# A change to a kernel

A Trainium2 kernel in raw Bass. Each change is traced through the code before it is run; then its result is given, and at the end why.

## The inputs

From the reference program:

~~~python
D_MODEL = 1024
BATCH = 1
SEQ = 256
DEPTH = 2
D_MIX = D_MODEL
D_RG = D_MIX // 2
RG_BLOCKS = 8
RG_BLOCK_W = D_RG // RG_BLOCKS
CONV_W = 4
RG_C = 8.0
GLA_HEADS = 4
GLA_VD = D_MIX - D_RG
GLA_KD = GLA_VD // 2
GLA_DK = GLA_KD // GLA_HEADS
GLA_DV = GLA_VD // GLA_HEADS
GLA_RANK = 16
GLA_TAU = 16.0
GLA_CHUNK = 64
D_IN = 2 * D_RG + 2 * GLA_KD + 2 * GLA_VD + GLA_RANK
D_FF = 2816
N_EXPERTS = 8
TOP_K = 2
N_DENSE = (DEPTH + 1) // 2
N_MOE = DEPTH // 2
EPS = 1e-6
DEPTH_2 = 1
GRID_W = 64
CTX_LEN = 256
HEAD_DIM = 64
A_HEADS = 4
R_HEADS = 4
R_DK = 64
R_DV = 128
A_QK = A_HEADS * 2 * HEAD_DIM
A_V = A_HEADS * 2 * HEAD_DIM
R_QK = R_HEADS * R_DK
R_V = R_HEADS * R_DV
D_IN_2 = 2 * A_QK + A_V + 2 * R_QK + 2 * R_V
D_MIX_2 = A_V + R_V
Q_BLOCK = 128
RET_CHUNK = 128
ROPE_BASE = 10000.0
N_EXPERTS_2 = 64
N_GROUPS = 8
TOPK_GROUPS = 4
TOP_K_2 = 8
D_EXPERT = D_MODEL // 4
D_SHARED = D_MODEL // 4
ROUTED_SCALE = 2.5
MOE_BLOCK = 128
NORM_EPS = 1e-6
_drawn_inputs = setup_inputs
def setup_inputs(seed=0):
    out = dict(first_inputs(seed))
    for name, value in second_inputs(seed + 1).items():
        if name != "x":
            out[name + "_2"] = value
    return out
def setup_inputs(seed=0):
    import zlib
    import numpy as np
    out = dict(_drawn_inputs(seed))
    spreads = {}
    factors = {'rg_ba': 31.975,
     'rg_bx': 6.36,
     'lambda_q2_2': 3.128,
     'lambda_k2_2': 8.0,
     'dattn_norm_g_2': 3.303,
     'ret_norm_g_2': 3.69}
    for name, (base, spread) in spreads.items():
        noise = np.random.default_rng([zlib.crc32(name.encode()), seed]).standard_normal(out[name].shape)
        drawn = base * np.exp(spread * noise) if base else spread * noise
        out[name] = __import__('jax').numpy.asarray(drawn.astype(out[name].dtype))
    for name, factor in factors.items():
        out[name] = (out[name] * factor).astype(out[name].dtype)
    return out
~~~

## The kernel

This version passes the check below. Parts that the changes do not touch are left out, as marked.

~~~python
from contextlib import ExitStack
import concourse.bass as bass
from concourse import mybir
F32 = mybir.dt.float32
U32 = mybir.dt.uint32
ALU = mybir.AluOpType
ACT = mybir.ActivationFunctionType
AX = mybir.AxisListType.X
P = 128
T = 256
TT = T // P
D = 1024
KD = D // P
CW = 256
RING = 9
# ... lines 16 to 18 left out
LAYERS = 2
RG = 512
CH = 64
NCH = T // CH
FF = 2816
# ... lines 24 to 30 stand in the diff
    0, 128, 256, 512, 768, 1024, 1152, 1408, 1664, 1668)
C_SU = C_IOTA + T
C_N = C_SU + P
V_ADAB, V_G1, V_G2 = 0, 48, 56
V_CONVW, V_CONVB, V_BA, V_BX, V_LAM, V_BG, V_GLAG, V_EXTRA = 64, 80, 84, 88, 92, 96, 98, 99
V_ROWS = 107
W_DG, W_RG, W_FG, W_C, W_CC = 64, 65, 66, 74, 82
# ... lines 38 to 72 left out
def build(nc, A, cst, rel, out):
    with ExitStack() as ctx:
        def sb(name, shape, dt=F32):
            return ctx.enter_context(nc.sbuf_tensor(name, shape, dt))
        sems = {}
        def sem(name):
            if name not in sems:
                sems[name] = ctx.enter_context(nc.semaphore(name))
            return sems[name]
        SLOT = KD * CW
        arena = sb("arena", [P, RING * SLOT + 11264 + 3 * 2048])
        TMP = arena[:, RING * SLOT:RING * SLOT + 11264]
        o3 = RING * SLOT + 11264
        mixf, Dretf, sqf = (arena[:, o3 + 2048 * n:o3 + 2048 * (n + 1)] for n in range(3))
        mixT = mixf.rearrange("p (k t) -> p k t", k=KD)
        Dret = Dretf.rearrange("p (h t) -> p h t", h=HEADS)
        sq = sqf.rearrange("p (k t) -> p k t", k=KD)
# ... lines 90 to 93 left out
        C = sb("C", [P, C_N])
        VT = sb("VT", [P, 3, P])
        VN = sb("VN", [P, 3, P])
        rstd = sb("rstd", [P, T])
        ffn_s = sb("ffn_s", [P, 2, T])
        ffn_a = sb("ffn_a", [P, 2, T])
# ... lines 100 to 110 left out
        meta = sb("meta", [P, 6, E2], mybir.dt.int32)
        ident = C[:, C_ID:C_ID + P]
        B = [ctx.enter_context(nc.psum_tensor(f"B{i}", [P, 512], F32)) for i in range(8)]
# ... lines 114 to 155 left out
        rope_t = ffn_a[:, :, :].rearrange("p b t -> p (b t)")
        heT = hflat[:, 2048:4096]
        Pe = ffn_g[:, 0:2, :]
        y1 = TMP[:, 0:KD * (A1 + T)].rearrange("p (k s) -> p k s", k=KD)
        w1s = TMP[:, 6144:6144 + 2 * (A1 + T)].rearrange("p (a s) -> p a s", a=TT)
        o2 = PAIR_SLOTS * SLOT
        first_round = dict(name="pair", P=ffn_g[:, 2, :], W=ffn_g[:, 3, :], heT=hflat[:, 2048:3072],
                           s=ffn_s[:, 0, :], a=ffn_a[:, 0, :], aw=ffn_g[:, 0:2, :].rearrange("p s t -> p (s t)"),
                           Y=hflat[:, 3072:4096])
        more_round = dict(name="more", P=arena[:, o2:o2 + 256], W=arena[:, o2 + 256:o2 + 512],
                          heT=arena[:, o2 + 512:o2 + 1536], s=ffn_s[:, 1, :], a=ffn_a[:, 1, :],
                          aw=arena[:, o2 + 1536:o2 + 2048], Y=arena[:, o2 + 2048:o2 + 3072])
        RT = TMP[:, 8192:]
        rank = rank_t[:, :, :]
        gts = small[:, 512:640].rearrange("p (a e) -> p a e", a=TT)
        msk = RT[:, 2304:2304 + 2 * E2].rearrange("p (a e) -> p a e", a=TT)
# ... lines 172 to 177 stand in the diff
        WIN2 = [1536, 1792, 2048, 2304, 512, 768, 1024, 1280, 0, 256, 2560, 2816]
        stream, uses, last_in = [], [0] * (RING + BESIDE), [None] * (RING + BESIDE)
        n_plain, next_slot, beside = [0], [0], range(RING, RING + BESIDE)
        def add(what, release, slot=None):
            if slot is None:
# ... lines 183 to 196 left out
        marks, base, tile0 = {}, {}, [0]
# ... lines 198 to 267 left out
        def ffn_weights(ph, s):
# ... lines 269 to 275 left out
            else:
                w1, w3, w2, c = A["exp_w1_2"][0][s], A["exp_w3_2"][0][s], A["exp_w2_2"][0][s], 0
# ... lines 278 to 281 left out
            return v1[:, :, bass.ts(c, CW)], v3[:, :, bass.ts(c, CW)], v2_[c]
        def slot_view(n):
            return arena[:, stream[n]["slot"] * SLOT:(stream[n]["slot"] + 1) * SLOT]
        def piece(n):
            return slot_view(n).rearrange("p (k f) -> p k f", k=KD)
        def piece_down(n):
            return slot_view(n).rearrange("p (k f) -> p k f", k=2)
        def arrived(eng, n, later=0):
            eng.wait_ge(piece_sem[stream[n]["slot"]], (later + stream[n]["use"]) * 16)
        def uses_per_expert(n):
            return 4 if stream[n]["slot"] < 6 else 3
# ... lines 293 to 298 stand in the diff
                p = stream[n]
                if p["free"] is not None:
                    name, value = p["free"]
                    sp.wait_ge(sem(name), value)
                if isinstance(p["what"], tuple):
                    ph, s, part = p["what"]
                    if ph == "f2":
                        s, part = 2 * s + part % 2, part // 2
                    dst = piece_down(n) if part == 2 else piece(n)
                    src = ffn_weights(ph, (s // STEPS1, s % STEPS1) if ph == "f1" else s)[part]
                else:
                    dst, src = piece(n), p["what"]
                sp.dma_start(dst, src).then_inc(piece_sem[p["slot"]], 16)
            def load_loop(ph, count, step):
                n0 = marks[ph][0]
                tiles = 2 * step(0, 0)[1]
                pieces = tiles // 2 * 3
                for n in range(n0, n0 + pieces):
                    load(n)
                with sp.Fori(1, count) as i:
                    for n in range(n0 + pieces, n0 + 2 * pieces):
                        name, value = stream[n]["free"]
                        sp.wait_ge(sem(name), i * tiles + (value - tiles))
                        part = (n - n0) % 3
# ... lines 323 to 328 stand in the diff
            for n in range(marks["win2"][0], marks["end"][0]):
                load(n)
            with sp.Fori(1, PAIRS // 2) as i:
                for n in range(marks["f2"][0], marks["end"][0]):
                    name, value = stream[n]["release"]
                    sp.wait_ge(sem(name), (i - 1) * 2 + value)
                    _, p, q = stream[n]["what"]
                    sp.dma_start(piece(n) if q < 4 else piece_down(n), ffn_weights("f2", i * 4 + (2 * p + q % 2))[q // 2])\
                      .then_inc(piece_sem[stream[n]["slot"]], 16)
            sp.wait_ge(sem("out_tile"), 2)
            sp.dma_start(out.rearrange("b (a p) d -> p (b a) d", p=P),
                         hflat[:, 0:2048].rearrange("p (a d) -> p a d", a=TT)).then_inc(sem("stored"), 16)
            sp.wait_ge(sem("stored"), 16)
        XN, CN = TMP[:, 0:2048], TMP[:, 2048:4096]
        @block.gpsimd
        def _(pool):
# ... lines 345 to 370 stand in the diff
            for k, name in enumerate(("lambda_q1_2", "lambda_k1_2", "lambda_q2_2", "lambda_k2_2")):
                pool.dma_start(small[:, 256 + 64 * k:320 + 64 * k],
                               A[name][0:1, :].to_broadcast([P, 64])).then_inc(sem("vec_in"), 16)
            def layer_weights(l):
                s = sem("small_w_in")
                pool.dma_start(wf[:], A["w_in"][l].rearrange("(k p) f -> p k f", p=P)[:, :, 2560:2576]).then_inc(s, 16)
                pool.dma_start(wg2[:], A["gla_wg2"][l]).then_inc(s, 16)
                for bd, name in ((wa_bd, "rg_wa"), (wx_bd, "rg_wx")):
                    for half in range(2):
                        src = A[name][l].rearrange("(c b) d e -> b d c e", b=2)[half]
                        pool.dma_start(bd[64 * half:64 * half + 64, :, 64 * half:64 * half + 64],
                                       src).then_inc(s, 16)
            pool.wait_ge(sem("pool_zero"), 2)
            layer_weights(0)
            pool.dma_start(router[:, :, 0:8], A["router_w"][0].rearrange("(k p) f -> p k f", p=P)).then_inc(sem("router_in"), 16)
# ... lines 386 to 388 left out
            pool.dma_start(router[:], A["router_w_2"][0].rearrange("(k p) f -> p k f", p=P)).then_inc(sem("router_in"), 16)
            pool.dma_start(small[:, 192:256], A["router_bias_2"][0:1, :].to_broadcast([P, 64])).then_inc(sem("router_in"), 16)
        def by_class(eng, c, body):
            for k, width in enumerate(CLASSES):
                with eng.If(c == k):
                    body(width)
        def load_meta(eng, row, e, most, least=0):
            return eng.value_load(meta[0:1, row, bass.ds(e, 1)], min_val=least, max_val=most)
        def further_rounds(eng, p, body):
            some = load_meta(eng, 0, p, 1)
            with eng.If(some == 1):
                for r in (3, 2):
                    flag = load_meta(eng, r, p, 1)
                    with eng.If(flag == 1):
                        body(load_meta(eng, 2 + r, p, 3 * PAIRS, 1), r)
                body(load_meta(eng, 1, p, 3 * PAIRS, 1), 1)
        def each_pair(eng, pair):
            pair(0, 0, 0, first=True)
            with eng.Fori(0, PAIRS // 2 - 1) as i:
# ... lines 408 to 414 stand in the diff
            def transpose_in(src, half):
                for k in range(KD):
                    last = nc.tensor.transpose(B[2 * half + k // 4][:, (k % 4) * P:(k % 4 + 1) * P],
                                               src[:, k * P:(k + 1) * P], ident)
                last.then_inc(sem("xin_ready"), 1)
            def ada_unit(n):
                name, u = units[n]
                pe.wait_ge(sem("ada_used"), unit_pieces_before(n + 1))
                for i in range(2):
                    for m in range(2):
                        o = 64 + 48 * i + 2 * u + m if name == "ada2" else 2 * (2 * u + i) + m
                        last = mm(B[7][:, o:o + 1], ffn_g[:, 2 * (n % 2) + i, m * P:(m + 1) * P], ones[:, 0:1],
# ... lines 427 to 434 stand in the diff
                arrived(pe, n)
                w = piece(n)
                for m in range(2):
                    dst = B[bank[m]][:, 0:width] if width > T else B[bank][:, m * T:(m + 1) * T]
                    for k in range(KD):
                        last = mm(dst, w[:, k, m * P:(m + 1) * P], rhs[:, k, 0:width],
                                  start=(k == 0), stop=(k == KD - 1))
                last.then_inc(sem("plain_used"), 1)
            def project_nat(n, bank, lhs):
                arrived(pe, n)
                w = piece(n)
                for a in range(len(lhs)):
                    for k in range(KD):
                        last = mm(B[bank[a // 2]][:, (a % 2) * CW:(a % 2 + 1) * CW], lhs[a](k), w[:, k, :],
                                  start=(k == 0), stop=(k == KD - 1))
                last.then_inc(sem("plain_used"), 1)
            def out_proj(name, banks, release):
                n0 = marks[name][0]
# ... lines 453 to 462 left out
            def mixer1(l):
# ... lines 464 to 468 left out
                n0 = marks[f"win{l}"][0]
# ... lines 470 to 515 left out
                for h in range(HEADS):
                    rows = slice(64 * (h % 2), 64 * (h % 2) + 64)
# ... lines 518 to 529 left out
                for b in range(2):
                    pe.wait_ge(sem("gla_sq_ready"), 2 * l + b + 1)
                    mm(B[b][:, :], ones[:], sqf[:, b * 512:(b + 1) * 512], start=True, stop=True).then_inc(sem("gla_ss_ready"), 1)
# ... lines 533 to 556 left out
            def up_tile(n, m, rhs, width, later=None, bank=4):
# ... lines 558 to 564 left out
                last.then_inc(sem("h_ready"), 1)
            def down_tile(n, m, a_value, width, first, last_tile, later=None):
                pe.wait_ge(sem("a_ready"), a_value)
# ... lines 568 to 570 left out
                for d in range(KD):
                    o = d * width
                    last = mm(B[o // 512][:, o % 512:o % 512 + width], w[:, m, d * P:(d + 1) * P],
                              ffn_a[:, m, 0:width], start=(first and o % 512 == 0), stop=last_tile,
                              skip_group_check=True)
                last.then_inc(sem("down_done"), 1)
            def dense(ph):
                starts, t0 = step_at[ph], base[ph]
# ... lines 579 to 581 left out
                for f in range(tiles):
# ... lines 583 to 587 left out
                    down_tile(starts[f // 2], f % 2, t0 + f + 1, T, f == 0, f + 1 == tiles)
# ... lines 589 to 591 left out
            def gather(g0, e, width):
                pe.wait_ge(sem("Pe_ready"), e + (g0 + 1))
                for half in range(2):
                    if width == 256 and half == 1:
                        pe.wait_ge(sem("heT_ready"), e * 2 + (2 * g0 + 1))
                    for kk in range(4):
                        k = 4 * half + kk
                        o = (half * 512 if width <= P else 0) + kk * width
                        for a in range(TT):
# ... lines 601 to 614 stand in the diff
                            later = lambda n: e * uses_per_expert(n) + i
                            av = e * (2 * STEPS1) + i * 6 + (t0 + 2 * s)
                            up_tile(n, 1, hh, width, later)
                            if first:
                                pe.wait_ge(sem("outs_read"), e + 2)
                            down_tile(n, 0, av + 1, width, first, False, later)
                            if not end:
                                up_tile(n + 3, 0, hh, width, later)
                            down_tile(n, 1, av + 2, width, False, end, later)
                        pe.wait_ge(sem("heT_ready"), e * 2 + 2)
                        up_tile(n0, 0, hh, width, lambda n: e * uses_per_expert(n))
                        for s in range(3):
                            step(s, first=(s == 0))
                        with pe.Fori(1, 3) as i:
                            for s in range(3):
                                step(s, i)
# ... lines 631 to 633 left out
            def pair_gather(b, v):
                pe.wait_ge(sem(b["name"] + "_P"), v)
                for half in range(2):
# ... lines 637 to 641 left out
                    last.then_inc(sem(b["name"] + f"_he{half}"), 1)
# ... lines 643 to 660 left out
            def pair_down(b, v, n, later):
# ... lines 662 to 664 left out
                for half in range(2):
# ... lines 666 to 670 left out
                    last.then_inc(sem(b["name"] + f"_y{half}"), 1)
# ... lines 672 to 706 left out
            def combine_slots(b0, blocks, y, ws):
                def turn(b):
                    if b:
                        pe.wait_ge(sem("block_in"), 2 * (b0 + b))
                    else:
                        pe.wait_ge(sem("outs_read"), E1 + 2)
                        pe.wait_ge(sem("w_kept"), E1)
# ... lines 714 to 727 left out
            def mixer2():
                n0 = marks["win2"][0]
# ... lines 730 to 757 left out
                for g in range(6):
                    if g >= 2:
                        pe.wait_ge(sem("rope_done"), g - 1)
                    for m in range(2):
                        src = [rq[:, m, :], rk[:, m, :], k2[:, m, T:], k2[:, 2 + m, T:], q2[:, m, :], q2[:, 2 + m, :]][g]
# ... lines 763 to 786 left out
                for b in range(2):
                    pe.wait_ge(sem("ret_sq"), b + 1)
                    mm(B[b][:, :], ones[:], sqf[:, b * 512:(b + 1) * 512], start=True, stop=True).then_inc(sem("ret_ss"), 1)
# ... lines 790 to 807 left out
            def ret_out(h):
# ... lines 809 to 817 left out
                for dr in range(2):
                    last = mm(dst, S2[r, h // 2, dr, :], qdec[r, dr, h // 2, :], start=False, stop=(dr == 1),
                              skip_group_check=True)
                last.then_inc(sem("ret_o"), 1)
            def att_T(g):
# ... lines 823 to 825 left out
                for c in range(4):
                    last = nc.tensor.transpose(B[4][:, c * P:(c + 1) * P], pex[:, g % 2, 0, c * P:(c + 1) * P], ident)
                last.then_inc(sem("aT_psum"), 1)
            def att_out(h):
                pe.wait_ge(sem("aT_ready"), 2 * h + 2)
                for c in range(4):
                    vt = [2, 3, 0, 1][c]
                    last = mm(B[5 + h // 2][:, (h % 2) * T:(h % 2 + 1) * T], v2[:, vt, h * P:(h + 1) * P],
                              paT[:, h % 2, c, :], start=(c == 0), stop=(c == 3))
                last.then_inc(sem("att_o"), 1)
                if h % 2:
                    pe.wait_ge(sem("att_sq"), h // 2 + 1)
                    mm(B[7][:, :], ones[:], sqf[:, (h // 2) * 512:(h // 2 + 1) * 512], start=True, stop=True).then_inc(sem("att_ss"), 1)
# ... lines 839 to 844 stand in the diff
            pe.wait_ge(sem("x_in"), 16)
            for a in range(TT):
                transpose_in(XN[:, a * D:(a + 1) * D], a)
            pe.wait_ge(sem("c_act"), 1)
# ... lines 849 to 853 left out
            for l in range(LAYERS):
# ... lines 855 to 878 left out
            pe.wait_ge(sem("outs_read"), E1 + 4)
# ... lines 880 to 884 left out
            for a in range(TT):
                for k in range(KD):
                    last = nc.tensor.transpose(B[2 * a + k // 4][:, (k % 4) * P:(k % 4 + 1) * P],
                                               xT[:, k, a * P:(a + 1) * P], ident)
                last.then_inc(sem("outT_ready"), 1)
        plain_at = {}
        for name in ("win0", "wout0", "win1", "wout1", "win2", "wout2"):
            plain_at[name] = marks[name][1]
        @block.scalar
        def _(act):
            fn = nc.scalar.activation
            count = [0]
            def link(ins):
                count[0] += 1
                ins.then_inc(sem("act_chain"), 1)
                act.wait_ge(sem("act_chain"), count[0])
            eps = small[:, 20:21]
            one = small[:, 21:22]
# ... lines 903 to 909 stand in the diff
                act.wait_ge(sem("h_ready"), value)
                fn(ffn_s[:, m, 0:width], B[4 + m][:, 0:width], ACT.Silu).then_inc(sem("s_ready"), 1)
            def dense(ph):
                for f in range(2 * len(step_at[ph])):
                    silu(f % 2, base[ph] + f + 1, T)
            def rows_of_h(l):
                for a in range(TT):
                    act.wait_ge(sem("hn_psum"), 2 * l + a + 1)
                    for half in range(2):
                        ins = fn(hn[:, a, half * 512:(half + 1) * 512], B[2 * a + half][:, :], ACT.Copy)
                    ins.then_inc(sem("outs_read"), 1)
            def keep_gathered(g0, e, width):
                for half in range(2):
                    act.wait_ge(sem("he_psum"), e * 2 + (2 * g0 + half + 1))
                    if width <= P:
                        ins = fn(heT[:, half * 4 * width:(half + 1) * 4 * width], B[6 + half][:, 0:4 * width], ACT.Copy)
                    else:
                        for b in range(2):
                            ins = fn(heT[:, half * 1024 + b * 512:half * 1024 + (b + 1) * 512], B[6 + b][:, :], ACT.Copy)
                    ins.then_inc(sem("heT_ready"), 1)
            def keep_outputs(y, value, start, width):
                act.wait_ge(sem("down_done"), value)
                per = 512 // width
                for b in range(KD // per):
                    ins = fn(y[:, b * per:(b + 1) * per, bass.ds(start, width)],
                             B[b][:, :].rearrange("p (k s) -> p k s", k=per), ACT.Copy)
                ins.then_inc(sem("outs_read"), 1)
            def experts1():
# ... lines 938 to 948 stand in the diff
                        keep_outputs(y1, e * (2 * STEPS1) + (t0 + 2 * STEPS1), start, width)
                    by_class(act, c, expert)
            def pair_keep_gathered(b, v):
                for half in range(2):
                    act.wait_ge(sem(b["name"] + f"_he{half}"), v)
                    fn(b["heT"][:, half * 512:(half + 1) * 512], B[5 + half][:, :], ACT.Copy).then_inc(sem(b["name"] + "_heT"), 1)
            def pair_silu(b, v):
                act.wait_ge(sem(b["name"] + "_h"), v)
                fn(b["s"], B[4][:, 0:CW], ACT.Silu).then_inc(sem(b["name"] + "_s"), 1)
            def pair_keep_outputs(b, v):
                act.wait_ge(sem(b["name"] + "_y0"), v)
                fn(b["Y"][:, 0:512], B[4][:, :], ACT.Copy).then_inc(sem(b["name"] + "_Y0"), 1)
            def experts2():
                f = first_round
                def pair(p, parity, later, first=False, last_one=False):
# ... lines 964 to 975 left out
            def combine_slots(b0, blocks):
                for b in range(blocks):
# ... lines 978 to 980 left out
                    fn(Yn[:, b % 2, 0:512], B[4][:, :], ACT.Copy).then_inc(sem("block_in"), 1)
            def mixer1(l):
                act.wait_ge(sem("flow_ready"), l + 1)
                fn(flT, B[4][0:16, 0:T], ACT.Copy).then_inc(sem("flT_ready"), 1)
                W = plain_at[f"win{l}"]
                for j in range(10):
# ... lines 987 to 1002 left out
                    if j == 1:
                        act.wait_ge(sem("lf_ready"), l + 1)
                        for m in range(2):
                            fn(tmp1[:, m * T:(m + 1) * T], B[5][:, m * T:(m + 1) * T], ACT.Abs,
                               bias=VT[:, l, V_BG + m:V_BG + m + 1]).then_inc(sem("act_chain"), 1)
# ... lines 1008 to 1013 left out
                    if j == 6:
                        for g in range(4):
                            act.wait_ge(sem("rgate_ready"), 4 * l + g + 1)
                            bank, dst, row, pair = ((4, rr, V_BA, 0), (5, rr, V_BA, 1), (6, ri, V_BX, 0), (4, ri, V_BX, 1))[g]
# ... lines 1018 to 1033 left out
                fn(kendn[:, :, :], B[4][:, :].rearrange("p (a f) -> p a f", a=2), ACT.Copy).then_inc(sem("kendn_done"), 1)
                for b in range(2):
                    act.wait_ge(sem("gla_o_ready"), 2 * l + b + 1)
                    fn(sqf[:, b * 512:(b + 1) * 512], B[2 + b][:, :], ACT.Square).then_inc(sem("gla_sq_ready"), 1)
# ... lines 1038 to 1047 left out
            def mixer2():
# ... lines 1049 to 1084 left out
                fn(S2[:, :, :, :], B[6][:, :].rearrange("p (h r v) -> p h r v", h=2, r=2), ACT.Copy).then_inc(sem("S2_ready"), 1)
                for b in range(2):
# ... lines 1087 to 1089 left out
                    fn(sqf[:, b * 512:(b + 1) * 512], B[2 + b][:, :], ACT.Square).then_inc(sem("ret_sq"), 1)
# ... lines 1091 to 1105 left out
            def att_copy(g):
# ... lines 1107 to 1110 left out
                fn(paT[:, h % 2, :, a * P:(a + 1) * P], B[4][:, :].rearrange("p (c t) -> p c t", c=4), ACT.Copy).then_inc(sem("aT_ready"), 1)
            def att_norm(b):
                act.wait_ge(sem("att_o"), 2 * b + 2)
                fn(sqf[:, b * 512:(b + 1) * 512], B[5 + b][:, :], ACT.Square).then_inc(sem("att_sq"), 1)
                act.wait_ge(sem("att_ss"), b + 1)
                fn(sqf[:, 1024 + b * 512:1024 + (b + 1) * 512], B[7][:, :], ACT.Sqrt, bias=eps, scale=1.0 / P).then_inc(sem("att_rms"), 1)
            act.dma_start(C[:], cst).then_inc(sem("const_in"), 16)
            act.dma_start(mixT[:, :, :].rearrange("p k t -> p (k t)"), rel).then_inc(sem("const_in"), 16)
            act.dma_start(XN.rearrange("p (a d) -> p a d", a=TT), A["x"].rearrange("b (a p) d -> p (b a) d", p=P)).then_inc(sem("x_in"), 16)
# ... lines 1120 to 1124 left out
            fn(sview[:, 1, :], VT[:, 2, W_CC:W_CC + 8], ACT.Silu).then_inc(sem("c_act"), 1)
# ... lines 1126 to 1133 left out
            act.wait_ge(sem("vec_in"), NVEC)
# ... lines 1135 to 1139 left out
            for h in range(HEADS):
                if h:
                    act.wait_ge(sem("D_ready"), h)
# ... lines 1143 to 1145 left out
                ins.then_inc(sem("Dexp_ready"), 1)
# ... lines 1147 to 1165 left out
            act.dma_start(CN.rearrange("p (a d) -> p a d", a=TT), A["ctx_2"].rearrange("b (a p) d -> p (b a) d", p=P)).then_inc(sem("ctx_in"), 16)
# ... lines 1167 to 1181 left out
            fn(RT[:, 0:128], B[7][:, 0:128], ACT.Sigmoid).then_inc(sem("top_exp"), 1)
# ... lines 1183 to 1189 left out
        def _(dve):
            V = nc.vector
            count = [0]
            def link(ins):
                count[0] += 1
                ins.then_inc(sem("dve_chain"), 1)
                dve.wait_ge(sem("dve_chain"), count[0])
            def done(ins, name, n):
                ins.then_inc(sem(name), 1)
                dve.wait_ge(sem(name), n)
# ... lines 1200 to 1245 left out
            def product(m, value, width):
                dve.wait_ge(sem("s_ready"), value)
                V.tensor_tensor(ffn_a[:, m, 0:width], ffn_s[:, m, 0:width], B[4 + m][:, T:T + width],
                                ALU.mult).then_inc(sem("a_ready"), 1)
# ... lines 1250 to 1255 left out
            def matrices(g0, e, ws, start):
# ... lines 1257 to 1261 left out
                iota = C[:, C_IOTA:C_IOTA + T]
                for a in range(TT):
                    ins = V.tensor_scalar(Pe[:, a, :], iota, rank[:, a, bass.ds(e, 1)], None, ALU.is_equal)
                ins.then_inc(sem("Pe_ready"), 1)
                if not isinstance(e, int):
                    dve.wait_ge(sem("w_kept"), e + g0)
                for a in range(TT):
                    ins = V.tensor_scalar(ws[:, a, bass.ds(start, T)], iota, rank[:, a, bass.ds(e, 1)],
                                          gts[:, a, bass.ds(e, 1)], ALU.is_equal, ALU.mult)
# ... lines 1271 to 1279 stand in the diff
                    by_class(dve, c, body)
                matrices(0, 0, w1s, load_meta(dve, 1, 0, A1))
                with dve.Fori(0, E1 - 1) as e:
                    start = load_meta(dve, 1, e + 1, A1)
                    matrices(0, e + 1, w1s, start)
                    tiles(e)
                tiles(E1 - 1)
            def pair_places(b, e, r):
                iota = C[:, C_IOTA + HALF * r:C_IOTA + HALF * (r + 1)]
                for a in range(TT):
                    for x in range(2):
                        o = a * P + HALF * x
                        ins = V.tensor_scalar(b["P"][:, o:o + HALF], iota, rank[:, a, bass.ds(e + x, 1)], None, ALU.is_equal)
                ins.then_inc(sem(b["name"] + "_P"), 1)
            def pair_gates(b, e, r):
                iota = C[:, C_IOTA + HALF * r:C_IOTA + HALF * (r + 1)]
# ... lines 1296 to 1331 left out
            def combine_slots(b0, blocks):
                for b in range(blocks):
# ... lines 1334 to 1337 left out
                    V.tensor_copy(PTs[:, b % 2, :], B[6][:, 0:T]).then_inc(sem("block_in"), 1)
            def places(l, E):
                for a in range(TT):
                    link(V.tensor_tensor_scan(mskx[:, a, 0:E], C[:, C_UP:C_UP + 1].to_broadcast([P, E]), msk[:, a, 0:E], 0.0,
                                              ALU.mult, ALU.add))
                    ins = V.tensor_tensor(mskx[:, a, 0:E], mskx[:, a, 0:E], msk[:, a, 0:E], ALU.subtract)
                    link(ins) if a == 0 else done(ins, "mask_ready", l + 1)
# ... lines 1345 to 1352 stand in the diff
                    c2 = RT[:, 0:E].rearrange("p (n x) -> p n x", x=2)
                    link(V.tensor_tensor(most.unsqueeze(2), c2[:, :, 0:1], c2[:, :, 1:2], ALU.max))
                    for r in (1, 2, 3):
                        link(V.tensor_scalar(more if r == 1 else flag, most, float(HALF * r), None, ALU.is_gt))
                        link(V.tensor_copy(meta[:, 0 if r == 1 else r, 0:PAIRS], more if r == 1 else flag))
                        if r > 1:
                            link(V.tensor_tensor(more, more, flag, ALU.add))
                    link(V.tensor_tensor_scan(flag, C[:, C_UP:C_UP + 1].to_broadcast([P, PAIRS]), more, 0.0,
                                              ALU.mult, ALU.add))
                    link(V.tensor_copy(meta[:, 1, 0:PAIRS], flag))
                    for r in (2, 3):
                        link(V.tensor_scalar(meta[:, 2 + r, 0:PAIRS], flag, 1.0 - r, None, ALU.add))
                for a in range(TT):
                    link(V.scalar_tensor_tensor(out=rank[:, a, 0:E], in0=B[7][:, (2 + a) * E:(3 + a) * E], scalar=1.0,
                                                in1=msk[:, a, 0:E], op0=ALU.add, op1=ALU.mult))
# ... lines 1368 to 1375 left out
            def add_mix(name, nth, banks, v):
# ... lines 1377 to 1383 left out
                dve.wait_ge(sem("x_part"), 4 * nth + 4)
            def mixer1(l):
# ... lines 1386 to 1436 left out
                for n in range(NCH - 1):
                    src = B[5 + n % 2][:, (n // 2) * T:(n // 2 + 1) * T].rearrange("p (a v) -> p a v", a=2)
# ... lines 1439 to 1457 left out
            def softplus():
# ... lines 1459 to 1474 left out
                for dr in range(2):
                    for pr in range(2):
                        for hh in range(2):
                            r = slice(64 * hh, 64 * hh + 64)
# ... lines 1479 to 1491 stand in the diff
                idx = RT[:, 32:48].bitcast(U32).rearrange("p (a e) -> p a e", a=2)
                link(V.tensor_copy(lg, B[7][:, 0:16].rearrange("p (a e) -> p a e", a=2)))
                for a in range(TT):
                    link(V.max(top[:, a, :], lg[:, a, :]))
# ... lines 1496 to 1503 left out
                for a in range(TT):
                    g = gts[:, a, 0:8]
                    t8, u8 = RT[:, 64:72], RT[:, 72:80]
# ... lines 1507 to 1548 left out
            def mixer2():
# ... lines 1550 to 1572 left out
                for h in range(HEADS):
# ... lines 1574 to 1576 left out
                    V.tensor_tensor(sD[:, h % 2, :], B[h % 2][:, :], Dret[:, h, :], ALU.mult).then_inc(sem("sD_ready"), 1)
# ... lines 1578 to 1622 left out
            done(V.tensor_copy(VT[:, 2, 0:W_ROWS], B[6][:, 2 * P:2 * P + W_ROWS]), "vec_done", 1)
            link(V.tensor_copy(small[:, 0:4], VT[:, 0, V_LAM:V_LAM + 4]))
            link(V.tensor_copy(small[:, 4:8], VT[:, 1, V_LAM:V_LAM + 4]))
            V.tensor_copy(small[:, 22:23], small[:, 20:21]).then_inc(sem("small_set"), 1)
            dve.wait_ge(sem("vec_in"), NVEC)
# ... lines 1628 to 1630 left out
                link(V.tensor_tensor(v, v, w, ALU.mult))
                link(V.tensor_reduce(small[:, 184 + k:185 + k], v, AX, ALU.add))
            V.tensor_copy(small[:, 22:23], small[:, 20:21]).then_inc(sem("lam_dot"), 1)
            softplus()
            dve.wait_ge(sem("lam_exp"), 1)
# ... lines 1636 to 1645 stand in the diff
                scale_cols(V_G2, l, l, 32, gcol_f)
                norm(2 * l, xT[:, :, :], lambda k: hT1[:, k, :], gcol, modc[:, l, 0:8])
                mixer1(l)
                norm(2 * l + 1, xT[:, :, :], lambda k: hT1[:, k, :], gcol_f, modc[:, l, 24:32])
                if l == 0:
                    dense("f0")
                    add_ffn("down_done", base["f0"] + 22, 1, 0)
                    modulation(1, 1, 0, ADA_UNITS + F0_UNITS)
                    modulation(2, 2, 64, ADA_UNITS + F0_UNITS)
                else:
                    top2_gates()
                    places(0, E1)
# ... lines 1658 to 1689 left out
def kernel(**inputs):
# ... lines 1691 to 1695 left out
    arrays, A = {}, {}
    for name in _INS:
# ... lines 1698 to 1701 left out
        A[name] = nc.dram_tensor(f"in_{name}", a.shape, F32, kind="ExternalInput").ap()
# ... lines 1703 to 1711 left out
~~~

## The check

Each version is built for the chip and then run in the instruction-level simulator with its race detector on. The run must end, and the outputs must be finite and agree with the reference within bounds. A version can fail by a data race, a semaphore race, a deadlock, NaN or inf, wrong values, a read of memory that it has not written, or a refusal by the build. The simulator fills memory that was never written with NaN and refuses most reads of bytes that still belong to an earlier tile.

## Change 1, to the kernel above

~~~diff
--- before.py
+++ after.py
@@ -24,7 +24,7 @@
 EPS = 1e-6
 LAM_INIT = 0.2
 HEADS = 4
-CLASSES = (128, 256)
+CLASSES = (64, 128, 256)
 E1, STEPS1, A1 = 8, FF // CW, 2 * T
 E2, PAIRS, HALF = 64, 32, 64
 C_ID, C_ROT, C_COS, C_SIN, C_SCAN, C_CAUS, C_UP, C_DOWN, C_TOK, C_IOTA = (
@@ -172,6 +172,8 @@
         mskx = RT[:, 2432:2432 + 2 * E2].rearrange("p (a e) -> p a e", a=TT)
         Yn = heT.rearrange("p (b d) -> p b d", b=2)
         PTs = ffn_g[:, 2:4, :]
+        ns, na = (v[:, :, :].rearrange("p b t -> p (b t)") for v in (ffn_s, ffn_a))
+        naT = PTs.rearrange("p b t -> p (b t)")
         def cols(w, c0):
             return w.rearrange("(k p) f -> p k f", p=P)[:, :, c0:c0 + CW]
         WIN1 = [1024, 1280, 0, 256, 1536, 1792, 2048, 2304, 512, 768]
@@ -293,6 +295,9 @@
         def unit_pieces_before(n):
             return sum(len(p) for p in unit_pieces[:n])
         block = ctx.enter_context(nc.Block())
+        def rows(eng, l, row, ap):
+            n = ap.shape[0]
+            eng.dma_start(VN[row:row + n, l, :], ap).then_inc(sem("vec_in" if l == 2 else "layer_vec_in"), 16)
         @block.sync
         def _(sp):
             def load(n):
@@ -323,6 +328,18 @@
                         dst = piece_down(n) if part == 2 else piece(n)
                         sp.dma_start(dst, ffn_weights(ph, step(i, (n - n0 - pieces) // 3)[0])[part])\
                           .then_inc(piece_sem[stream[n]["slot"]], 16)
+            for l in range(LAYERS):
+                rows(sp, l, V_ADAB, A["ada_b"][l].rearrange("(a p) -> a p", p=P))
+                rows(sp, l, V_G1, A["norm_mix_g"][l].rearrange("(a p) -> a p", p=P))
+                rows(sp, l, V_G2, A["norm_ffn_g"][l].rearrange("(a p) -> a p", p=P))
+                rows(sp, l, V_CONVW, A["rg_conv_w"][l].rearrange("w (a p) -> (w a) p", p=P))
+                rows(sp, l, V_CONVB, A["rg_conv_b"][l].rearrange("(a p) -> a p", p=P))
+                rows(sp, l, V_BA, A["rg_ba"][l].rearrange("(a p) -> a p", p=P))
+                rows(sp, l, V_BX, A["rg_bx"][l].rearrange("(a p) -> a p", p=P))
+                rows(sp, l, V_LAM, A["rg_lambda"][l].rearrange("(a p) -> a p", p=P))
+                rows(sp, l, V_BG, A["gla_bg"][l].rearrange("(a p) -> a p", p=P))
+                rows(sp, l, V_GLAG, A["gla_norm_g"][l].rearrange("(a p) -> a p", p=P))
+                rows(sp, l, V_EXTRA, (A["c"][0] if l == 0 else A["final_g"]).rearrange("(a p) -> a p", p=P))
             for n in range(marks["f1"][0]):
                 load(n)
             load_loop("f1", E1, lambda i, s: ((i, s), STEPS1))
@@ -345,26 +362,11 @@
             nc.gpsimd.memset(ones[:], 1.0).then_inc(sem("ones_ready"), 1)
             nc.gpsimd.memset(wa_bd[:], 0.0).then_inc(sem("pool_zero"), 1)
             nc.gpsimd.memset(wx_bd[:], 0.0).then_inc(sem("pool_zero"), 1)
-            def rows(l, row, ap):
-                n = ap.shape[0]
-                pool.dma_start(VN[row:row + n, l, :], ap).then_inc(sem("vec_in"), 16)
-            for l in range(LAYERS):
-                rows(l, V_ADAB, A["ada_b"][l].rearrange("(a p) -> a p", p=P))
-                rows(l, V_G1, A["norm_mix_g"][l].rearrange("(a p) -> a p", p=P))
-                rows(l, V_G2, A["norm_ffn_g"][l].rearrange("(a p) -> a p", p=P))
-                rows(l, V_CONVW, A["rg_conv_w"][l].rearrange("w (a p) -> (w a) p", p=P))
-                rows(l, V_CONVB, A["rg_conv_b"][l].rearrange("(a p) -> a p", p=P))
-                rows(l, V_BA, A["rg_ba"][l].rearrange("(a p) -> a p", p=P))
-                rows(l, V_BX, A["rg_bx"][l].rearrange("(a p) -> a p", p=P))
-                rows(l, V_LAM, A["rg_lambda"][l].rearrange("(a p) -> a p", p=P))
-                rows(l, V_BG, A["gla_bg"][l].rearrange("(a p) -> a p", p=P))
-                rows(l, V_GLAG, A["gla_norm_g"][l].rearrange("(a p) -> a p", p=P))
-                rows(l, V_EXTRA, (A["c"][0] if l == 0 else A["final_g"]).rearrange("(a p) -> a p", p=P))
             for row, name in ((V_ADAB, "ada_b_2"), (V_G1, "norm1_g_2"), (V_G2, "norm2_g_2"),
                               (W_DG, "dattn_norm_g_2"), (W_RG, "ret_norm_g_2"), (W_C, "c_2")):
-                rows(2, row, A[name][0].rearrange("(a p) -> a p", p=P))
-            rows(2, W_FG, A["final_norm_g_2"].rearrange("(a p) -> a p", p=P))
-            rows(2, W_CC, A["c_ctx_2"].rearrange("(a p) -> a p", p=P))
+                rows(pool, 2, row, A[name][0].rearrange("(a p) -> a p", p=P))
+            rows(pool, 2, W_FG, A["final_norm_g_2"].rearrange("(a p) -> a p", p=P))
+            rows(pool, 2, W_CC, A["c_ctx_2"].rearrange("(a p) -> a p", p=P))
             for k, name in enumerate(("ret_decay_fwd_2", "ret_decay_bwd_2")):
                 pool.dma_start(small[:, 8 + 4 * k:12 + 4 * k],
                                A[name][0:1, :].to_broadcast([P, 4])).then_inc(sem("vec_in"), 16)
@@ -408,7 +410,7 @@
                 pair(i * 2 + 1, 1, i)
                 pair(i * 2 + 2, 0, i + 1)
             pair(PAIRS - 1, 1, PAIRS // 2 - 1, last_one=True)
-        NVEC = 16 * (2 * 11 + 8 + 6)
+        NVEC, NVEC_LAYERS = 16 * (8 + 6), 16 * 2 * 11
         @block.tensor
         def _(pe):
             mm = nc.tensor.matmul
@@ -427,8 +429,9 @@
                                   start=True, stop=True)
                 last.then_inc(sem("ada_psum"), 1)
             def norm(n, bank=6):
-                pe.wait_ge(sem("sq_ready"), n + 1)
                 for k in range(KD):
+                    if k % 4 == 0:
+                        pe.wait_ge(sem("sq_ready"), 2 * n + 1 + k // 4)
                     last = mm(B[bank][:, 0:T], ones[:], sq[:, k, :], start=(k == 0), stop=(k == KD - 1))
                 last.then_inc(sem("ss_ready"), 1)
             def project_T(n, bank, rhs, width=T):
@@ -601,14 +604,61 @@
                             last = mm(B[6 + o // 512][:, o % 512:o % 512 + width], hn[:, a, k * P:(k + 1) * P],
                                       Pe[:, a, 0:width], start=(a == 0), stop=(a == 1))
                     last.then_inc(sem("he_psum"), 1)
+            def narrow_expert(e):
+                n0, t0 = marks["f1"][0], base["f1"]
+                turn0 = load_meta(pe, 2, e, E1 * STEPS1, 1)
+                nth = load_meta(pe, 3, e, E1, 1)
+                halves = [(x, slice(HALF * x, HALF * (x + 1))) for x in range(2)]
+                def up(s, later):
+                    n = n0 + 3 * s
+                    for part in range(2):
+                        arrived(pe, n + part, later(n + part))
+                        for k in range(KD):
+                            for x, r in halves:
+                                last = mm(B[4 + s % 3][r, part * T:part * T + P], heT[:, k * HALF:(k + 1) * HALF],
+                                          piece(n + part)[:, k, x * P:(x + 1) * P], start=(k == 0), stop=(k == KD - 1))
+                        last.then_inc(sem("h_ready"), 1)
+                def step(s, i=0, first=False, end=False):
+                    n = n0 + 3 * s
+                    later = lambda n: e * uses_per_expert(n) + i
+                    if not end:
+                        up(s + 1, later)
+                    pe.wait_ge(sem("a_ready"), e * (2 * STEPS1) + i * 6 + (t0 + 2 * s + 2))
+                    o = P * (s % 3)
+                    nc.tensor.transpose(B[7][:, 0:P], na[:, o:o + P], ident).then_inc(sem("narrow_turned"), 1)
+                    if first:
+                        pe.wait_ge(sem("outs_read"), e + 2)
+                    pe.wait_ge(sem("narrow_aT"), turn0 + i * 3 + s)
+                    arrived(pe, n + 2, later(n + 2))
+                    for m in range(2):
+                        for x, r in halves:
+                            last = mm(B[0][r, :], naT[:, o + HALF * m:o + HALF * (m + 1)],
+                                      piece_down(n + 2)[:, m, x * 512:(x + 1) * 512],
+                                      start=(first and m == 0), stop=end, skip_group_check=True)
+                        last.then_inc(sem("down_done"), 1)
+                pe.wait_ge(sem("heT_ready"), e * 2 + 2)
+                up(0, lambda n: e * uses_per_expert(n))
+                for s in range(3):
+                    step(s, first=(s == 0))
+                with pe.Fori(1, 3) as i:
+                    for s in range(3):
+                        step(s, i)
+                for s in range(9, STEPS1):
+                    step(s, end=(s + 1 == STEPS1))
+                pe.wait_ge(sem("narrow_out"), nth)
+                for j in range(4):
+                    last = nc.tensor.transpose(B[1][:, j * P:(j + 1) * P], ns[:, j * P:(j + 1) * P], ident)
+                last.then_inc(sem("narrow_outT"), 1)
             def experts1():
                 n0, t0 = marks["f1"][0], base["f1"]
                 pe.wait_ge(sem("outs_read"), 2)
                 pe.wait_ge(sem("meta_ready"), 1)
                 with pe.Fori(0, E1) as e:
-                    c = load_meta(pe, 0, e, 1)
+                    c = load_meta(pe, 0, e, 2)
                     def expert(width):
                         gather(0, e, width)
+                        if width == HALF:
+                            return narrow_expert(e)
                         hh = lambda k: heT[:, k * width:(k + 1) * width]
                         def step(s, i=0, first=False, end=False):
                             n = n0 + 3 * s
@@ -839,6 +889,7 @@
                     pe.wait_ge(sem("att_rms"), h // 2 + 1)
             pe.wait_ge(sem("const_in"), 32)
             pe.wait_ge(sem("vec_in"), NVEC)
+            pe.wait_ge(sem("layer_vec_in"), NVEC_LAYERS)
             for l, n in ((0, V_ROWS), (1, V_ROWS), (2, W_ROWS)):
                 last = nc.tensor.transpose(B[6][:, l * P:l * P + n], VN[0:n, l, :], ident[0:n, 0:n])
             last.then_inc(sem("vec_ready"), 1)
@@ -903,7 +954,9 @@
             def norm(n, src):
                 if n >= 1:
                     act.wait_ge(sem("h_norm"), n)
-                fn(sq[:, :, :], src, ACT.Square).then_inc(sem("sq_ready"), 1)
+                for half in range(2):
+                    k = slice(4 * half, 4 * half + 4)
+                    fn(sq[:, k, :], src[:, k, :], ACT.Square).then_inc(sem("sq_ready"), 1)
                 act.wait_ge(sem("ss_ready"), n + 1)
                 fn(rstd[:], B[6][:, 0:T], ACT.Sqrt, bias=eps, scale=1.0 / D).then_inc(sem("rms_ready"), 1)
             def silu(m, value, width):
@@ -938,11 +991,31 @@
                 act.wait_ge(sem("meta_ready"), 1)
                 t0 = base["f1"]
                 fn(small[:, 19:20], small[:, 20:21], ACT.Silu)
+                def narrow_expert(e, start):
+                    nth = load_meta(act, 3, e, E1, 1)
+                    def silus(s, i=0):
+                        act.wait_ge(sem("h_ready"), e * (2 * STEPS1) + i * 6 + (t0 + 2 * s + 2))
+                        for half in range(2):
+                            o = HALF * half
+                            fn(ns[:, P * (s % 3) + o:P * (s % 3) + o + HALF], B[4 + s % 3][:, o:o + HALF],
+                               ACT.Silu).then_inc(sem("s_ready"), 1)
+                    with act.Fori(0, 3) as i:
+                        for s in range(3):
+                            silus(s, i)
+                    for s in range(9, STEPS1):
+                        silus(s)
+                    act.wait_ge(sem("down_done"), e * (2 * STEPS1) + (t0 + 2 * STEPS1))
+                    fn(ns, B[0][:, :], ACT.Copy).then_inc(sem("narrow_out"), 1)
+                    act.wait_ge(sem("narrow_outT"), nth)
+                    fn(y1.rearrange("p (x j) s -> p j x s", x=2)[:, :, :, bass.ds(start, HALF)],
+                       B[1][:, :].rearrange("p (j x s) -> p j x s", j=4, x=2), ACT.Copy).then_inc(sem("outs_read"), 1)
                 with act.Fori(0, E1) as e:
-                    c = load_meta(act, 0, e, 1)
+                    c = load_meta(act, 0, e, 2)
                     start = load_meta(act, 1, e, A1)
                     def expert(width):
                         keep_gathered(0, e, width)
+                        if width == HALF:
+                            return narrow_expert(e, start)
                         with act.Fori(0, STEPS1) as s:
                             for m in range(2):
                                 silu(m, e * (2 * STEPS1) + s * 2 + (t0 + m + 1), width)
@@ -1271,9 +1344,27 @@
                 ins.then_inc(sem("w_kept"), 1)
             def experts1():
                 t0 = base["f1"]
+                def narrow_expert(e):
+                    turn0 = load_meta(dve, 2, e, E1 * STEPS1, 1)
+                    def step(s, i=0):
+                        o = P * (s % 3)
+                        for half in range(2):
+                            h = HALF * half
+                            dve.wait_ge(sem("s_ready"), e * (2 * STEPS1) + i * 6 + (t0 + 2 * s + 1 + half))
+                            V.tensor_tensor(na[:, o + h:o + h + HALF], ns[:, o + h:o + h + HALF],
+                                            B[4 + s % 3][:, T + h:T + h + HALF], ALU.mult).then_inc(sem("a_ready"), 1)
+                        dve.wait_ge(sem("narrow_turned"), turn0 + i * 3 + s)
+                        V.tensor_copy(naT[:, o:o + P], B[7][:, 0:P]).then_inc(sem("narrow_aT"), 1)
+                    with dve.Fori(0, 3) as i:
+                        for s in range(3):
+                            step(s, i)
+                    for s in range(9, STEPS1):
+                        step(s)
                 def tiles(e):
-                    c = load_meta(dve, 0, e, 1)
+                    c = load_meta(dve, 0, e, 2)
                     def body(width):
+                        if width == HALF:
+                            return narrow_expert(e)
                         with dve.Fori(0, STEPS1) as s:
                             for m in range(2):
                                 product(m, e * (2 * STEPS1) + s * 2 + (t0 + m + 1), width)
@@ -1345,8 +1436,16 @@
                 dve.wait_ge(sem("places_psum"), l + 1)
                 cnt, first = B[7][:, 0:E], B[7][:, E:2 * E]
                 if l == 0:
-                    link(V.tensor_scalar(meta[:, 0, 0:E], cnt, float(CLASSES[0]), None, ALU.is_gt))
+                    big, narrow, nth = RT[:, 0:E], RT[:, 64:64 + E], RT[:, 72:72 + E]
+                    link(V.tensor_scalar(big, cnt, float(CLASSES[0]), None, ALU.is_gt))
+                    link(V.tensor_scalar(narrow, big, -1.0, 1.0, ALU.mult, ALU.add))
+                    link(V.scalar_tensor_tensor(out=meta[:, 0, 0:E], in0=cnt, scalar=float(CLASSES[1]), in1=big,
+                                                op0=ALU.is_gt, op1=ALU.add))
                     link(V.tensor_copy(meta[:, 1, 0:E], first))
+                    link(V.tensor_tensor_scan(nth, C[:, C_UP:C_UP + 1].to_broadcast([P, E]), narrow, 0.0,
+                                              ALU.mult, ALU.add))
+                    link(V.tensor_scalar(meta[:, 2, 0:E], nth, float(STEPS1), 1.0 - STEPS1, ALU.mult, ALU.add))
+                    link(V.tensor_copy(meta[:, 3, 0:E], nth))
                 else:
                     most, flag, more = RT[:, 64:96], RT[:, 96:128], RT[:, 128:160]
                     link(V.tensor_copy(RT[:, 0:E], cnt))
@@ -1479,13 +1578,12 @@
                             h = 2 * pr + hh
                             link(V.tensor_copy(small[r, 80 + 2 * dr + pr:81 + 2 * dr + pr], small[r, 72 + 4 * dr + h:73 + 4 * dr + h]))
                 V.tensor_copy(small[:, 22:23], small[:, 20:21]).then_inc(sem("lg_ready"), 1)
-            def decays():
-                for h in range(HEADS):
-                    dve.wait_ge(sem("Dexp_ready"), h + 1)
-                    ef, eb = TMP[:, 4096:4608], TMP[:, 4608:5120]
-                    link(V.tensor_tensor(ef, ef, mixT[:, 4:6, :].rearrange("p k t -> p (k t)"), ALU.mult))
-                    link(V.tensor_tensor(eb, eb, mixT[:, 6:8, :].rearrange("p k t -> p (k t)"), ALU.mult))
-                    done(V.tensor_tensor(Dret[:, h, :], ef, eb, ALU.add), "D_ready", h + 1)
+            def decays(h):
+                dve.wait_ge(sem("Dexp_ready"), h + 1)
+                ef, eb = TMP[:, 4096:4608], TMP[:, 4608:5120]
+                link(V.tensor_tensor(ef, ef, mixT[:, 4:6, :].rearrange("p k t -> p (k t)"), ALU.mult))
+                link(V.tensor_tensor(eb, eb, mixT[:, 6:8, :].rearrange("p k t -> p (k t)"), ALU.mult))
+                done(V.tensor_tensor(Dret[:, h, :], ef, eb, ALU.add), "D_ready", h + 1)
             def top2_gates():
                 dve.wait_ge(sem("logits_ready"), 1)
                 lg, top, idx, idf = (RT[:, 16 * n:16 * n + 16].rearrange("p (a e) -> p a e", a=2) for n in range(4))
@@ -1636,10 +1734,11 @@
             link(V.tensor_tensor(small[:, 188:189], small[:, 186:187], small[:, 187:188], ALU.subtract))
             link(V.tensor_scalar(small[:, 188:189], small[:, 188:189], LAM_INIT, None, ALU.add))
             link(V.tensor_scalar(small[:, 189:190], VT[:, 2, W_DG:W_DG + 1], 1.0 - LAM_INIT, None, ALU.mult))
-            decays()
             dve.wait_ge(sem("c_act"), 1)
             for n in range(ADA_UNITS):
                 ada_unit(n)
+                if n < HEADS:
+                    decays(n)
             modulation(0, 1, 0, ADA_UNITS)
             for l in range(LAYERS):
                 scale_cols(V_G1, l, l, 8, gcol)
~~~

### Trace

1. The hunks in order.
- `CLASSES` becomes (64, 128, 256).
- `ns`, `na`, `naT` are views of `ffn_s`, `ffn_a` and `ffn_g[:, 2:4]`.
- `rows` moves to block level. Layer rows go to the sync queue on `layer_vec_in`, the third set stays on the pool queue on `vec_in`, and `NVEC` is split.
- PE and ACT `norm` split `sq_ready` into two halves.
- `narrow_expert` is added on PE (B0, B1, B4–B7), ACT and DVE, with `narrow_turned`, `narrow_aT`, `narrow_out`, `narrow_outT`.
- `places` writes meta rows 0–3 for l == 0.
- `decays` is interleaved with `ada_unit`; PE gains a wait on `layer_vec_in`.

2. Counts of the split loads. Pool issues 6+2 rows plus 2 decays plus 4 lambdas, which is 14 DMAs, and `NVEC` = 16*14. Sync issues 11 per layer, 22 in all, and `NVEC_LAYERS` = 16*22. Each wait takes the full total, so no partial count is trusted. PE is the printed reader of `VN`, and `pe.wait_ge(sem("layer_vec_in"), NVEC_LAYERS)` precedes its transposes. The other `vec_in` waiters read `small`, which still increments `vec_in`.

3. Norm. For n=0 ACT brings `sq_ready` to 1, then 2; PE waits 1 before k=0 and 2 before k=4. For n=1 the waits are 3 and 4. Can ACT overwrite `sq` early? It waits `ss_ready` n+1 before leaving each norm, and that increment sits on the last matmul. Any other `sq_ready` user would be in left-out lines.

4. Decays. ACT printed order is `c_act`, then the `Dexp_ready` loop, which waits `D_ready` h. DVE now waits `c_act` first, then alternates. Could ACT block DVE? `c_act` is raised before that loop, so the wait closes. DVE's `ada_unit` body and the value of `ADA_UNITS` are left out; nothing printed makes ACT's exponent loop a producer for them.

5. Meta. Counts 40, 100, 200 give `big` 0, 1, 1 and row 0 = 0, 1, 2, matching `CLASSES` and `load_meta(..., 2)`. `nth` is an inclusive scan of `narrow`, with the same `C_UP` broadcast column that the pairs use. Row 2 = 11*nth - 10: first narrow expert 1, second 12. Values of -10 occur only where nth is 0, hence the expert is not narrow and that row is never loaded. Each instruction has one PSUM tensor input at most, and all are linked.

6. Gather at width 64. Half 0 fills `B[6][:, 0:256]` and half 1 `B[7][:, 0:256]`. ACT copies each to `heT[:, half*256:...]`, so chunk k sits at 64k, which is what `up` reads. PE waits `heT_ready` e*2+2 before reusing B6 or B7.

7. `up`. Output is `B[4 + s % 3][r, part*T:part*T+P]`, M=64, N=128, with r rows 0–63 or 64–127. Do the two interleaved groups clear each other's bits? The Trainium skill's PSUM page confines a start to the bank on the quadrants written; quadrants 0–1 and 2–3 are distinct, so no. Part 1's start clears part 0's bits only after part 0 is complete and leaves its data. `h_ready` rises 2 per step, 22 per expert, as in the wide path.

8. Trips. The static steps s=0,1,2 are followed by i=1,2 covering tiles 3–8, then s=9,10. In trip i=2, s=2 calls `up(3)`, which is tile 9, with `later` = e*uses+2 on the slot's second use. Step 9 calls `up(10)`, and step 10 has `end`. DVE and ACT use `Fori(0, 3)` with i*6, giving the same counts. `narrow_aT` at e's last step is turn0+10, so the next expert starts at turn0+11, matching row 2.

9. Reuse of buffers. `up(s+3)` is issued in step s+2, after a_ready for s+1, so B4+s%3, `ns` and `na` of step s are finished. B7 is rewritten only after PE waited `narrow_aT` of the prior step. `naT` slot s+3 is written only after transpose s+3, which follows down s on PE. B0 waits `outs_read` e+2. No deadlock appears: PE runs one tile ahead, ACT follows `h_ready`, DVE follows `s_ready` and `narrow_turned`.

10. Arithmetic of the down path. `na` holds token t of feature half x at row 64x+t. Transposed, `naT[:, o+64m:...]` is feature 128m+f by token, matching `piece_down(...)[:, m, ...]`. `B[0]` row 64x+t holds outputs 512x onward. After the final transpose, chunk j, column 64x+t is output chunk 4x+j, which `"p (x j) s -> p j x s"` addresses. The values agree; 8 counts sum to 512 slots, so the gaps are filled by later experts.

11. ACT against DVE on the hidden bank. ACT waits `h_ready` for both parts, so PE writes and ACT reads are separate. ACT then issues two Silus, both from the same bank:
`fn(ns[...], B[4 + s % 3][:, o:o + HALF], ACT.Silu).then_inc(sem("s_ready"), 1)`, o=0 then o=64.
DVE waits `t0 + 2 * s + 1 + half`. With half=0 that is met after the first Silu alone, and it reads `B[4 + s % 3][:, T + h:T + h + HALF]`. For e=0, s=0, the wait is t0+1; ACT's second Silu reads B4 columns 64:128 while DVE reads B4 columns 256:320, all 128 partitions.

12. Does anything order those two? ACT's second Silu waits for nothing after the first. DVE's first product waits only for count +1; the +2 wait guards only its second product. PE is not involved. So there is no order in either direction. In the wide path `silu(m)` and `product(m)` use B[4+m] one after the other, and the next Silu is in the other bank, so that overlap is not present there.

13. Is read against read a fault? The PSUM page of the Trainium skill says any two engines on one bank and quadrant at once raise a collision, ACT-read with VectorE-read at disjoint columns included, and the reads may return wrong data. It recurs at every narrow step, 11 per narrow expert. It needs an expert with at most 64 tokens; 512 assignments over 8 experts average 64, so some expert has at most 64 in every case.

14. Remaining check: shared data bytes. `ns` half 0 is read by DVE while ACT writes half 1, at disjoint columns; that is ordinary SBUF and clean. `ns` is wholly overwritten from B0 only after the final `down_done`.

15. Weighing. Indices, counts, reuse and values hold in the printed lines. The one fault found is the unordered same-bank access of ACT and DVE on B4–B6, met at the first narrow expert. There is no overlap of bytes and no write, so a detector that counts only writes would let it through; that keeps a pass quite possible. The forecast is a PSUM bank conflict.

Verdict before the run: it fails with a data race (chance of passing: 45 in 100).

### Result

The version failed with a data race.

~~~text
PsumBankConflict: PSUM bank conflict (core 0): DVE READ(B4) and the earlier Activation READ(B4) both use PSUM bank 4, partitions 0-31, and nothing orders them: the earlier instruction is Activation instruction #175 and engine DVE is only synchronized with Activation instructions through #174.
Prior Instruction I-6862 : ACT Activation out=[dt.float32@ffn_s_set+64:[[512, 128], [1, 64]]] in=[dt.float32@B4_set+64:[[512, 128], [1, 64]], 0, 1, 0] func=ActivationFunctionType.Silu  update:S[s_ready]++1
Current Instruction I-9945 : DVE TensorTensor wait:S[s_ready]>=R[DVE_tmp_9942] out=[dt.float32@ffn_a_set:[[512, 128], [1, 64]]] in=[dt.float32@ffn_s_set:[[512, 128], [1, 64]], dt.float32@B4_set+256:[[512, 128], [1, 64]]] op=AluOpType.mult  update:S[a_ready]++1
~~~

## Trying a fix

Steps 11 to 13 found it. DVE `TensorTensor` reads B4 at +256 after the first Silu, Activation through #174, while #175 reads B4 at +64. Both products must wait for both Silus, which the larger `s_ready` count supplies.

~~~diff
--- before.py
+++ after.py
@@ -1351,5 +1351,5 @@
                         for half in range(2):
                             h = HALF * half
-                            dve.wait_ge(sem("s_ready"), e * (2 * STEPS1) + i * 6 + (t0 + 2 * s + 1 + half))
+                            dve.wait_ge(sem("s_ready"), e * (2 * STEPS1) + i * 6 + (t0 + 2 * s + 2))
                             V.tensor_tensor(na[:, o + h:o + h + HALF], ns[:, o + h:o + h + HALF],
                                             B[4 + s % 3][:, T + h:T + h + HALF], ALU.mult).then_inc(sem("a_ready"), 1)
~~~

Both products now follow both Silus of their step. The next Silus use another bank, and a bank returns only after PE has waited on `a_ready`. The count is reached without any DVE product of that step, so no cycle arises, and totals stay at 22 per expert. B0, B1 and B7 appear ordered by their own waits. The remaining risk is a later fault in the narrow path that the early stop hid; a pass is likely. Chance of passing: 85 in 100.

The patched version passed the check.

The pass confirms that the larger `s_ready` count orders the first product behind both Silus, and that no further fault showed in the narrow path; the patched version was not run on a chip. The patch cures the fault. It gives up the overlap of the first product with the second Silu. The second pass of the `half` loop repeats a wait already met, which is harmless. The other printed pieces need no such mend.

## Why change 1 failed

The rule: two engines may not use one PSUM bank and quadrant unordered, reads against reads included, as the Trainium skill's PSUM page says. Before the change `silu(m)` and `product(m)` shared bank 4 + m, one Silu to a bank, so the product's wait covered it.

A chip would be harmed too if the reads overlap: the page measures error status 1004 and mostly wrong data for colliding readers.

The trace in hindsight. Steps 11 to 13 decided it and hold. Step 15 doubted that a detector would count two reads; the first result settles that it does.

Recounted and sound: 14 and 22 loads, 11 steps per narrow expert, turn0 + 10 at the last step, and 512 assignments over 8 experts, so at least one has 64 or fewer.

Step 2's claim about the other `vec_in` waiters, step 4's on `ada_unit` and step 12's on the wide path rest partly on left-out lines. The patched version's pass agrees with the closings of steps 2 to 10 as far as one run shows.

To carry over. When one PSUM bank is consumed in pieces by ScalarE and VectorE, check that each VectorE access is ordered, before or after, against every ScalarE access to the same bank and quadrant, not only against the one whose data it needs; two unordered reads there conflict even at disjoint columns.
